# A change to a kernel

A Trainium2 kernel in raw Bass. Each change is traced through the code before it is run; then its result is given, and at the end why.

## The inputs

From the reference program:

~~~python
D_MODEL = 1024
BATCH = 1
SEQ = 256
DEPTH = 2
GRID_W = 64
CTX_LEN = 256
N_MIXERS = 4
HEAD_DIM = 64
ATTN_SCALE = HEAD_DIM ** -0.5
ROPE_THETA = 10000.0
NORM_EPS = 1e-6
Q_BLOCK = 128
N_MOD = 6
DA_HEADS = D_MODEL // (2 * HEAD_DIM)
NA_HEADS = D_MODEL // HEAD_DIM
NA_ROWS_MAX = 8
NA_COLS = 16
LRU_WIDTH = D_MODEL
LRU_BLOCK = 256
LRU_BLOCKS = LRU_WIDTH // LRU_BLOCK
LRU_CONV = 4
LRU_C = 8.0
GQA_Q_HEADS = D_MODEL // HEAD_DIM
GQA_KV_HEADS = GQA_Q_HEADS // 4
D_FF = 4 * D_MODEL
N_FOX = 6
N_DSA = 5
N_SB = 5
N_IDX_HEADS = 8
IDX_DIM = 64
TOPK_MAX = 256
N_MEM = 256
N_CA_HEADS = 4
CA_HEAD_DIM = 128
D_FF_2 = 2816
N_BRANCH = 3
HALF_STEP = 0.5
FGATE_BIAS_OFFSET = 3.0
FOX_W = N_FOX * HEAD_DIM
DSA_W = N_DSA * HEAD_DIM
SB_W = N_SB * HEAD_DIM
CA_W = N_CA_HEADS * CA_HEAD_DIM
IN_SPLITS = (3 * FOX_W, N_FOX, 3 * DSA_W, N_IDX_HEADS * IDX_DIM, IDX_DIM, N_IDX_HEADS, 3 * SB_W, N_BRANCH * D_MODEL)
_drawn_inputs = setup_inputs
def setup_inputs(seed=0):
    out = dict(first_inputs(seed))
    for name, value in second_inputs(seed + 1).items():
        if name != "x":
            out[name + "_2"] = value
    return out
def setup_inputs(seed=0):
    import zlib
    import numpy as np
    out = dict(_drawn_inputs(seed))
    spreads = {}
    factors = {'norm1_g': 6.374,
     'norm2_g': 3.005,
     'a_q_norm_g': 8.0,
     'a_k_norm_g': 8.0,
     'a_lambda_q1': 4.54,
     'a_lambda_k1': 5.833,
     'a_lambda_q2': 4.504,
     'a_lambda_k2': 5.464,
     'a_subln_g': 5.749,
     'b_q_norm_g': 8.0,
     'b_k_norm_g': 8.0,
     'b_rpb': 8.0,
     'ffn1_norm_2': 4.157,
     'mix_norm_2': 2.883,
     'b_fgate_2': 49.704,
     'ca_norm_2': 8.0,
     'mem_norm_2': 8.0,
     'ffn2_norm_2': 5.457,
     'final_norm_2': 7.895}
    for name, (base, spread) in spreads.items():
        noise = np.random.default_rng([zlib.crc32(name.encode()), seed]).standard_normal(out[name].shape)
        drawn = base * np.exp(spread * noise) if base else spread * noise
        out[name] = jnp.asarray(drawn.astype(out[name].dtype))
    for name, factor in factors.items():
        out[name] = (out[name] * factor).astype(out[name].dtype)
    return out
~~~

## The kernel

This version passes the check below. Parts that the changes do not touch are left out, as marked.

~~~python
import math
from contextlib import ExitStack
import numpy as np
import concourse.bass as bass
from concourse import mybir
F32 = mybir.dt.float32
F32R = mybir.dt.float32r
# ... lines 8 to 13 stand in the diff
S = 256
CTX = slice(0, S)
LAT = slice(S, 2 * S)
ALL = slice(0, 2 * S)
DEPTH = 2
HEAD = 64
GRID_W = 64
# ... lines 21 to 27 left out
EPS = 1e-6
DA_HEADS = D // (2 * HEAD)
NA_HEADS = D // HEAD
NA_COLS, NA_ROWS_MAX = 16, 8
RPB_R, RPB_C = 2 * NA_ROWS_MAX - 1, 2 * NA_COLS - 1
N_FOX, N_DSA, N_SB, N_IDX = 6, 5, 5, 8
TOPK = min(256, S // 4)
LAST_Q = HEAD + N_IDX
FOX_W, DSA_W, SB_W = N_FOX * HEAD, N_DSA * HEAD, N_SB * HEAD
# ... lines 37 to 46 left out
CA_SCALE = float(np.float32(P ** -0.5))
LAM_INIT = 0.8 - 0.6 * math.exp(-0.3 * 0)
NEG = -3.0e38
# ... lines 50 to 55 left out
BANKS = 4
# ... lines 57 to 79 left out
    pa = np.zeros((P, P))
# ... lines 81 to 115 left out
LATE_CONST = CONST["minus"][0]
# ... lines 117 to 143 stand in the diff
    def more(self, sem, n=1):
        self.count[sem.name] = self.count.get(sem.name, 0) + n
        return self.count[sem.name]
def units(kind):
    if kind == "diff":
        return [(h, t, 512 if t >= 2 else 256) for h in range(DA_HEADS) for t in (2, 3, 0, 1)]
    if kind == "mem":
        return [(h, t, 256) for h in range(CA_HEADS) for t in range(2)]
# ... lines 152 to 159 stand in the diff
    return h if rest == 0 and 0 <= h < N_SB else None
STICK_STEPS = 2 * (N_SB - 1) + 8
STICK_FROM = 2 * N_FOX
# ... lines 163 to 179 left out
MOD_GROUPS = ((0, FIRST_MOD), (FIRST_MOD, 16), (FIRST_MOD + 16, 16), (FIRST_MOD + 32, 8))
MOD_COPIED = {18: 2, 32: 3}
MOD_FOLDED = {18: 2, 34: 3}
# ... lines 183 to 189 stand in the diff
OUT_SPLITS = (4 * DA_HEADS + 2, 4 * DA_HEADS + 6)
def program(nc, I, out):
    ctx = ExitStack()
    with ctx:
        start = (nc.sbuf_base + 31) // 32 * 32
        here, where = [start], {}
        ctx.enter_context(nc.sbuf_tensor("arena", [P, ARENA // 4], F32))
        def over(name, shape, at, dt=F32):
            where[name] = at
            return nc.alloc_sbuf_tensor_at(name, shape, dt, offset=at)
# ... lines 200 to 205 left out
        def sem(name):
            sems[name] = ctx.enter_context(nc.semaphore(name))
            return sems[name]
        XT = place("XT", [P, KT, 2 * S])
        HTh = place("HTh", [P, KT, 2 * S], F32R)
        HTl = place("HTl", [P, KT, 2 * S], F32R)
        HTf = over("HTf", [P, KT, 2 * S], where["HTh"])
        Oa = over("Oa", [P, KT, 2 * S], where["HTl"])
        BIG = place("BIG", [P, 14336])
# ... lines 215 to 223 left out
        MOD = place("MOD", [P, DEPTH, N_MOD * KT, 2])
        AM = place("AM", [P, 2, KT, 2])
        gq = place("gq", [P, 6])
        lamt = place("lamt", [P, 8])
# ... lines 228 to 230 left out
        XQ = place("XQ", [P, 2, 2 * S])
        T12 = place("T12", [P, 2, S])
        T1, T2 = T12[:, 0, :], T12[:, 1, :]
        NT = T12[:, :, :].rearrange("p a b -> p (a b)")
        Lb = place("Lb", [P, 4, 512])
        Pb = place("Pb", [P, 6, 512])
        PT = place("PT", [P, 2, 512])
        TMP = place("TMP", [P, 2, 512])
        SQ = place("SQ", [P, 2, 512])
        RQ = place("RQ", [P, 2, 512])
        mx = place("mx", [P, 2, 4])
# ... lines 242 to 247 stand in the diff
        top8 = place("top8", [P, 8])
# ... lines 249 to 254 left out
        def C(name):
            a, n = CONST[name]
            return con[:, a:a + n]
# ... lines 258 to 269 left out
        Qa, Ka, Va = big(0, 8, 512), big(4096, 8, 512), big(8192, 4, D)
        Qn = big(0, 8, S)
        bias = [BIG[:, 2048:4096], BIG[:, 12288:14336], HTf[:, 4:8, :], Oa[:, 4:8, :]]
        bias = [(x if c < 2 else x.rearrange("p a b -> p (a b)")).rearrange("p (t h k) -> p t h k", t=2, h=4)
                for c, x in enumerate(bias)]
        FQ, FV = big(0, N_FOX, S), big(1536, 2, FOX_W)
        DQ, DK, DV = big(2304, 3, S), big(3072, 3, S), big(3840, 2, DSA_W)
# ... lines 277 to 285 left out
        Z, ZL = big(4480, 3, 512), big(0, 4, 512)
# ... lines 287 to 294 left out
        def bias_rows(c):
            out = []
            for t in range(2):
                for r in range(2):
                    at = 4 * c * RPB_R * RPB_C + (NA_ROWS_MAX - 1 - 2 * t - r) * RPB_C + NA_COLS - 1
                    for h in range(4):
                        src = bass.AP(tensor=I["b_rpb"].tensor, offset=at + h * RPB_R * RPB_C - (GRID_W - 1),
# ... lines 302 to 305 left out
        def near_pt(s):
            return PT if s % 2 == 0 else SQ
        X_AT, MEM_AT = 8, 0
# ... lines 309 to 319 stand in the diff
        w_split = sem("w_split")
        t_ready = sem("t_ready")
# ... lines 322 to 345 left out
        rr_ready = sem("rr_ready")
# ... lines 347 to 353 stand in the diff
        fb_ready = sem("fb_ready")
# ... lines 355 to 369 left out
        log_ready = sem("log_ready")
# ... lines 371 to 424 left out
        def head_out(w, heads, last=slice(0, HEAD)):
# ... lines 426 to 517 left out
        for name, key in (("norm1", "norm1_g"), ("norm2", "norm2_g"), ("bmod", "b_mod"), ("ffn1", "ffn1_norm_2"),
                          ("mix", "mix_norm_2"), ("ca", "ca_norm_2"), ("mem", "mem_norm_2"), ("ffn2", "ffn2_norm_2"),
                          ("subln", "a_subln_g")):
            put_rows(name, I[key].rearrange("l (k p) -> (l k) p", p=P))
        put_rows("final", I["final_norm_2"].rearrange("(k p) -> k p", p=P))
        for name, key in (("aq", "a_q_norm_g"), ("ak", "a_k_norm_g"), ("bq", "b_q_norm_g"), ("bk", "b_k_norm_g")):
# ... lines 524 to 532 left out
        def _(pe):
            seen = Seen()
            state = {"block": 0, "raw": 0, "split": 0, "used": 0}
            def mm(o, lhsT, rhs, start, stop, full=None):
                m = nc.tensor.matmul(o, lhsT=lhsT, rhs=rhs, start=start, stop=stop)
                if full is not None:
                    m.then_inc(full, 1)
            def turn(o, x, full=None):
                m = nc.tensor.transpose(o, x, C("ident"))
                if full is not None:
                    m.then_inc(full, 1)
# ... lines 544 to 572 left out
            def group(pool, key, o, pairs):
                if pool.taken():
                    pe.wait_ge(pool.free, pool.taken())
                bank = pool.take(key)
                for i, (a, b, ready) in enumerate(pairs):
                    if ready is not None:
                        ready()
                    last = i == len(pairs) - 1
                    mm(o(bank), a, b, i == 0, last, pool.full if last else None)
# ... lines 582 to 601 left out
            def side_by_side(keys, N, tiles, weight, x, tile_ready=lo_ready, between=lambda k: None):
                banks = []
                for pool, key in keys:
                    if pool.taken():
                        pe.wait_ge(pool.free, pool.taken())
# ... lines 607 to 613 stand in the diff
                            m.then_inc(pool.full, 1)
# ... lines 615 to 672 left out
            def modulation(i):
# ... lines 674 to 687 left out
# ... lines 688 to 705 stand in the diff
                        u = i - 2
                        n = todo[u][2] // P
                        pe.wait_ge(pn_ready, seen.more(pn_ready))
                        if A.taken():
                            pe.wait_ge(a_free, A.taken())
                        b = A.take((tag, "T", u))
                        src = Pb[:, u % 3 * 2, :]
                        for t in range(n):
                            turn(b[:, t * P:(t + 1) * P], src[:, t * P:(t + 1) * P], a_full if t == n - 1 else None)
                    if i >= 3:
                        u = i - 3
                        h, qt, nk = todo[u]
                        pe.wait_ge(a_free, A.nth((tag, "T", u)))
# ... lines 719 to 721 left out
                    also(i)
                behind(len(todo) + 2)
# ... lines 724 to 730 stand in the diff
                        pair, t = NEAR_STEPS[s]
                        for m in range(2):
                            if V.taken():
                                pe.wait_ge(v_free, V.taken())
# ... lines 735 to 758 left out
            def first_layer(i):
# ... lines 760 to 796 left out
                for n in range(2, 4):
                    tokens_major(A, ("v", i, n), split_slot(), CTX_TOKS + LAT_TOKS)
                    if i == 0:
                        next_modulation(order + n)
                if i == 0:
# ... lines 802 to 827 stand in the diff
                    near_attention(("att", i))
                    pe.wait_ge(v_free, V.nth((("att", i), "O", len(NEAR_STEPS) - 1)))
                    N, tc = S, LAT
# ... lines 831 to 837 stand in the diff
                    pe.wait_ge(mod_copied, len(MOD_GROUPS))
                    A.width = BANKS
# ... lines 840 to 900 left out
            def mixer(l):
# ... lines 902 to 950 left out
                def gate(j):
# ... lines 952 to 955 left out
# ... lines 956 to 970 stand in the diff
                def mix_rows(h):
                    return slice(0, HEAD) if h == N_FOX + N_DSA - 1 else slice(0, P)
                def branch(br, columns_):
                    at, heads = ((O_AT["fox"], N_FOX), (O_AT["dsa"], N_DSA), (O_AT["sb"], N_SB))[br]
# ... lines 975 to 1009 left out
                def behind(i):
                    if i < 2:
                        index(3 + i)
# ... lines 1013 to 1020 stand in the diff
                for j in range(LATE_GATES, GATE_TILES):
# ... lines 1022 to 1028 left out
            def cross(l):
                mem = quarters(lambda k: MEM_AT + k)
                linear(A, ("ck", l), 0, (0, P), mem, S, True)
                norm(("ca", l), LAT)
# ... lines 1033 to 1039 stand in the diff
                def beside(i):
                    if i < 2:
                        tokens_major(A, ("cv", l, i), split_slot(), [(MEM_AT, t) for t in range(2)])
                    if i == 2:
                        linear(A, ("cq", l), 2, (0, P), hx, S)
                def values(h, t):
# ... lines 1046 to 1052 stand in the diff
            pe.wait_ge(ident_in, 16)
# ... lines 1054 to 1073 left out
        def _(act):
            seen = Seen()
            steps = [0]
            def step(ins):
                steps[0] += 1
                ins.then_inc(act_step, 1)
                act.wait_ge(act_step, steps[0])
            qn_base = [0]
            prepared = [0]
            def prepare(parts=(0, 1)):
                p = prepared[0]
                if p == len(splits):
                    return
                prepared[0] += parts[-1]
                i = splits[p]
                if parts[0] == 0:
                    act.wait_ge(w_ready[i % RING], loaded(i))
                    if p >= SPLIT:
                        full, value = done[splits[p - SPLIT]]
                        act.wait_ge(full, value)
                for half in parts:
                    for rows, a, b in halves_of(i)[half]:
                        ins = nc.scalar.activation(Wh[rows, p % SPLIT, a:b], ring[rows, i % RING, a:b], ACT.Copy)
                    ins.then_inc(w_hi, 1)
            def rounded(hi, t):
                act.wait_ge(t_ready, seen.more(t_ready))
                nc.scalar.activation(hi, t, ACT.Copy).then_inc(hi_ready, 1)
# ... lines 1101 to 1117 left out
            def inverse_root(root, mean, sums, count):
                nc.scalar.activation(root, sums, ACT.Ln, bias=C("eps"), scale=1.0 / count).then_inc(log_ready, 1)
                nc.scalar.activation(mean, sums, ACT.Identity, bias=C("eps"), scale=1.0 / count)
                act.wait_ge(log_ready, seen.more(log_ready))
                nc.scalar.activation(root, root, ACT.Exp, scale=-0.5).then_inc(a_free, 1)
# ... lines 1123 to 1143 left out
            def copy(key, dst, src, scale=1.0, func=ACT.Copy):
                act.wait_ge(a_full, A.nth(key))
                b = A.bank(key)
                nc.scalar.activation(dst, src(b), func, scale=scale).then_inc(a_free, 1)
            def copy_group(g):
# ... lines 1149 to 1152 left out
                nc.scalar.activation(modtwo[:, g % 2, :], mod_sum[:, 0:256], ACT.Copy).then_inc(mod_copied, 1)
            def copy_folded(g):
                act.wait_ge(a_full, A.nth(("modt", g)))
                b = A.bank(("modt", g))
                if g >= 2:
# ... lines 1158 to 1173 stand in the diff
                        n = todo[u][2]
                        copy((tag, "T", u), PT[:, u % 2, 0:n], lambda b: b[:, 0:n])
# ... lines 1176 to 1187 left out
            def first_layer(i):
# ... lines 1189 to 1228 left out
                for n in range(4):
# ... lines 1230 to 1233 left out
                    if i or n < 2:
# ... lines 1235 to 1262 stand in the diff
                    N, tc = S, LAT
# ... lines 1264 to 1369 left out
            def mixer(l):
# ... lines 1371 to 1393 left out
                def stick(step_):
                    h = stick_step(step_, 1)
                    if h is not None:
                        act.wait_ge(v_free, V.nth(("z", l, h)))
                        e = ZL[:, h % 4, :]
                        step(nc.scalar.activation(e, Z[:, h % 3, :], ACT.Abs))
                        step(nc.scalar.activation(e, e, ACT.Exp, scale=-1.0))
                        nc.scalar.activation(e, e, ACT.Ln, bias=C("ones")[:, 0:1]).then_inc(z_log, 1)
                    h = stick_step(step_, 5)
                    if h is not None:
                        act.wait_ge(v_free, V.nth(("za", l, h)))
                        nc.scalar.activation(TMP[:, h % 2, :], ZL[:, h % 4, :], ACT.Exp).then_inc(z_exp, 1)
# ... lines 1406 to 1411 left out
                def beside(i):
# ... lines 1413 to 1415 left out
                        prepare()
# ... lines 1417 to 1423 stand in the diff
                opened(0, KT)
# ... lines 1425 to 1442 left out
            def cross(l):
# ... lines 1444 to 1453 left out
                def beside(i):
# ... lines 1455 to 1457 left out
                        prepare()
# ... lines 1459 to 1465 stand in the diff
                nc.scalar.dma_start(xtok[:, t, :], src[t // 2][:, t % 2, :]).then_inc(tok_in, 16)
            nc.scalar.dma_start(con[:, P:LATE_CONST], I["pack"][:, P:LATE_CONST]).then_inc(const_in, 16)
            act.wait_ge(v_full, V.nth("cond"))
# ... lines 1469 to 1485 left out
        def _(dve):
# ... lines 1487 to 1489 left out
            def step(ins):
                steps[0] += 1
                ins.then_inc(dve_step, 1)
                dve.wait_ge(dve_step, steps[0])
# ... lines 1494 to 1504 left out
            def prepare(parts=(0, 1)):
                p = prepared[0]
                if p == len(splits):
                    return
                prepared[0] += parts[-1]
                i = splits[p]
                for half in parts:
                    dve.wait_ge(w_hi, 2 * p + half + 1)
                    for rows, a, b in halves_of(i)[half]:
                        ins = v.tensor_tensor(Wl[rows, p % SPLIT, a:b], ring[rows, i % RING, a:b],
                                              Wh[rows, p % SPLIT, a:b].bitcast(F32), ALU.subtract)
                    ins.then_inc(w_split, 1)
            def rest(hi, lo, t):
                dve.wait_ge(hi_ready, seen.more(hi_ready))
                v.tensor_tensor(lo, t, hi.bitcast(F32), ALU.subtract).then_inc(lo_ready, 1)
                dve.wait_ge(lo_ready, seen.more(lo_ready))
# ... lines 1521 to 1569 left out
            def newton(r, x, t):
                step(v.scalar_tensor_tensor(t, r, -0.5, r, ALU.mult, ALU.mult))
                step(v.tensor_tensor(t, t, x, ALU.mult))
                step(v.scalar_tensor_tensor(r, t, 1.5, r, ALU.add, ALU.mult))
# ... lines 1574 to 1616 left out
            def residual(keys, factor, tiles=range(KT), per_block=0):
                for k in tiles:
                    dve.wait_ge(v_full, V.nth(keys(k)))
                    b = V.bank(keys(k))
                    v.scalar_tensor_tensor(XT[:, k, LAT], b[:, 0:S], factor, XT[:, k, LAT],
                                           ALU.mult, ALU.add).then_inc(v_free, 1)
                    if per_block and (k + 1) % per_block == 0:
                        prepare()
# ... lines 1625 to 1654 stand in the diff
                        copy_in((tag, "O", i - 3), dst[0], lambda b: b[r, 0:P], *dst[1:])
                    also(i)
            def sub(h):
                return slice(h % 2 * HEAD, h % 2 * HEAD + HEAD)
# ... lines 1659 to 1702 left out
            def first_layer(i):
# ... lines 1704 to 1735 left out
# ... lines 1736 to 1762 stand in the diff
                    near_attention(("att", i))
                    N, tc = S, LAT
# ... lines 1765 to 1864 left out
            def mixer(l):
# ... lines 1866 to 1952 left out
                def mix_mask(h, t, n):
# ... lines 1954 to 1960 stand in the diff
                    prepare()
                dve.wait_ge(a_free, A.nth((("g", l), GATE_TILES - 1)))
# ... lines 1963 to 1967 left out
                    normed_quarters(CTX, lambda k: col("mem", l * KT + k), RM[:, :], MEM_AT, memory_tiles(n))
            def cross(l):
# ... lines 1970 to 1976 stand in the diff
# ... lines 1977 to 2014 left out
        def _(pool):
# ... lines 2016 to 2019 left out
            def step(ins):
                steps[0] += 1
                ins.then_inc(pool_step, 1)
                pool.wait_ge(pool_step, steps[0])
# ... lines 2024 to 2055 left out
            for tile, p0, n, lo, hi, src in row_loads:
                pool.dma_start(rowt[p0:p0 + n, tile, lo:hi], src).then_inc(rows_in, 16)
# ... lines 2058 to 2063 stand in the diff
            for c in range(2):
                for dst, src in bias_rows(c):
                    pool.dma_start(dst, src).then_inc(bias_in, 16)
# ... lines 2067 to 2096 left out
                        nc.gpsimd.tensor_tensor(z, z, C("before"), ALU.mult).then_inc(z_one, 1)
# ... lines 2098 to 2101 left out
                        nc.gpsimd.tensor_tensor(w, w, C("before"), ALU.mult).then_inc(z_att, 1)
# ... lines 2103 to 2154 left out
~~~

## The check

Each version is built for the chip and then run in the instruction-level simulator with its race detector on. The run must end, and the outputs must be finite and agree with the reference within bounds. A version can fail by a data race, a semaphore race, a deadlock, NaN or inf, wrong values, a read of memory that it has not written, or a refusal by the build. The simulator fills memory that was never written with NaN and refuses most reads of bytes that still belong to an earlier tile. The race detector takes semaphore waits and drains, with what follows from them, as order. Queue order serves between TensorE's matmuls and transposes, except in the row-tile case below; on another engine it does not order a compute instruction's write after an earlier compute instruction's read, whatever the distance. It also counts as data races, when nothing orders them, two engines on one PSUM bank and 32-partition quadrant, reads included; two matmuls from different row tiles of one tiling mode into one bank and quadrant; and two Pool instructions in which different Q7 cores both read or both write the same 16 partitions, the cores being counted from each operand's start partition. A wait on an engine's compute instruction covers its earlier compute instructions. Most reads of SBUF or PSUM bytes last written under another tensor's name are refused, padding included.

## Change 1, to the kernel above

~~~diff
--- before.py
+++ after.py
@@ -8,6 +8,7 @@
 I32 = mybir.dt.int32
 ALU = mybir.AluOpType
 ACT = mybir.ActivationFunctionType
+AXIS = mybir.AxisListType
 P = 128
 D = 1024
 KT = D // P
@@ -117,27 +118,36 @@
 class Pool:
     def __init__(self, banks, full, free):
         self.banks, self.full, self.free = banks, full, free
-        self.n, self.emptied, self.where = 0, 0, {}
-        self.width, self.order, self.last = BANKS, [], {}
+        self.n, self.emptied, self.where, self.otherwise = 0, 0, {}, set()
+        self.width, self.order, self.last, self.left_out = BANKS, [], {}, 0
     def following(self):
-        return (self.order[-1] + 1) % self.width if self.order else 0
+        return (self.order[-1] + 1 + self.left_out) % self.width if self.order else 0
+    def even(self):
+        self.left_out = self.following() % 2
     def take(self, key):
         assert key not in self.where, key
         t = self.where[key] = self.n
         self.n += 1
         at = self.following()
         self.order.append(at)
+        self.left_out = 0
         self.last[at] = t
         return self.banks[at]
+    def taken_at(self, key):
+        return self.banks[self.order[self.where[key]]]
     def taken(self):
         return self.last.get(self.following(), -1) + 1
     def nth(self, key):
         return self.where[key] + 1
     def bank(self, key):
         t = self.where[key]
+        while self.emptied in self.otherwise:
+            self.emptied += 1
         assert t == self.emptied, (key, t, self.emptied)
         self.emptied += 1
         return self.banks[self.order[t]]
+    def emptied_otherwise(self, key):
+        self.otherwise.add(self.where[key])
 class Seen:
     def __init__(self):
         self.count = {}
@@ -152,8 +162,8 @@
     return [(h, t, P * (t + 1)) for h in range(N_FOX + N_DSA) for t in range(2)]
 MASK_FROM = 3
 NEAR_STEPS = [(pair, t) for pair in range(NA_HEADS // 2) for t in range(2)]
-def head_norm(i, lag):
-    h, rest = divmod(i - lag, 4)
+def last_unit(i, lag):
+    h, rest = divmod(i - lag - 3, 4)
     return h if rest == 0 and 0 <= h < DA_HEADS else None
 def stick_step(i, lag):
     h, rest = divmod(i - lag, 2)
@@ -183,7 +193,7 @@
 MOD_ADDED = {2: 1, 23: 2, 36: 3}
 def modulation_group(n):
     return next((g, n - first) for g, (first, count) in enumerate(MOD_GROUPS) if first <= n < first + count)
-HEAD_NORM_STEPS = 4 * DA_HEADS + 9
+HEAD_NORM_STEPS = 4 * DA_HEADS + 10
 NORMS = ([("n1", 0), ("n2", 0), ("n1", 1), ("n2", 1), ("nm",)]
          + [key for l in range(DEPTH) for key in ((("f", l, 1), "n"), ("mix", l), ("ca", l), (("f", l, 2), "n"))] + [("fin",)])
 POOLED = [(("f", l, which), "n") for l in range(DEPTH) for which in (1, 2)] + [("fin",)]
@@ -242,6 +252,12 @@
         nm = place("nm", [P, 2, 2])
         rs = place("rs", [P, 3, 2])
         rr = place("rr", [P, 3, 2])
+        scalars = where["Lb"] + 4 * 2 * 512
+        lsum = over("lsum", [P, 3, 2, 4], scalars)
+        osum = over("osum", [P, 3, 4], scalars + 96)
+        omean = over("omean", [P, 2, 4], scalars + 160)
+        oroot = over("oroot", [P, 2, 4], scalars + 192)
+        otmp = over("otmp", [P, 4], scalars + 224)
         score = XQ
         nkeep = RQ[:, 1, :].rearrange("p (t k) -> p t k", k=S)
         work = RQ[:, 0, 0:S]
@@ -309,11 +325,13 @@
         O_AT = {"fox": 0, "dsa": 3, "sb": 6, "near": 0, "mem": 0}
         M_AT = (9, 10, 11, 12, 13, 14, 15, 8)
         pa = [ctx.enter_context(nc.psum_tensor(f"pa{i}", [P, 512], F32)) for i in range(BANKS)]
-        pv = [ctx.enter_context(nc.psum_tensor(f"pv{i}", [P, 512], F32)) for i in range(BANKS)]
+        pairs_ = [ctx.enter_context(nc.psum_tensor(f"pv{i}", [P, 2, 512], F32)) for i in range(BANKS // 2)]
+        pv = [pairs_[i // 2][:, i % 2, :] for i in range(BANKS)]
         a_full, a_free = sem("a_full"), sem("a_free")
         v_full, v_free = sem("v_full"), sem("v_free")
         A, V = Pool(pa, a_full, a_free), Pool(pv, v_full, v_free)
         mod_sum = pa[BANKS - 1]
+        O_BANK = pa[BANKS - 2]
         w_ready = [sem(f"w_ready{i}") for i in range(RING)]
         w_used = sem("w_used")
         w_hi = sem("w_hi")
@@ -347,7 +365,15 @@
         dv_ready = sem("dv_ready")
         p_ready = sem("p_ready")
         pn_ready = sem("pn_ready")
-        o_sq = sem("o_sq")
+        mx_ready = sem("mx_ready")
+        o_full = sem("o_full")
+        o_free = sem("o_free")
+        os_ready = sem("os_ready")
+        om_ready = sem("om_ready")
+        or_ready = sem("or_ready")
+        rn_ready = sem("rn_ready")
+        on_ready = sem("on_ready")
+        oh_ready = sem("oh_ready")
         lam_p = sem("lam_p")
         lam_e = sem("lam_e")
         pos_in = sem("pos_in")
@@ -607,7 +633,8 @@
                     banks.append(pool.take(key))
                 for k in range(tiles):
                     between(k)
-                    pe.wait_ge(tile_ready, seen.more(tile_ready))
+                    if tile_ready is not None:
+                        pe.wait_ge(tile_ready, seen.more(tile_ready))
                     for j, (pool, key) in enumerate(keys):
                         m = passes(banks[j][:, 0:N], weight(k, j), x(k), k == 0, k == tiles - 1)
                         if k == tiles - 1:
@@ -688,18 +715,63 @@
                 fold_group(0)
             def next_modulation(n):
                 modulation_block(FIRST_MOD + n)
-            def attention(tag, kind, todo, scores, values, dv, o_rows, also=lambda i: None, behind=lambda i: None):
+            def diff_attention(tag, todo, behind):
+                A.width = 2
+                V.even()
+                def outputs_turned(i):
+                    h = last_unit(i, 9)
+                    if h is not None:
+                        pe.wait_ge(on_ready, h + 1)
+                        if A.taken():
+                            pe.wait_ge(a_free, A.taken())
+                        b = A.take((tag, "OT", h))
+                        for t in range(4):
+                            turn(b[:, t * P:(t + 1) * P], Oa[:, h, t * P:(t + 1) * P], a_full if t == 3 else None)
                 for i in range(len(todo) + 3):
                     if i < len(todo):
-                        for m in range(2 if kind == "diff" else 1):
-                            pairs = scores(*todo[i], m)
+                        h, t, n = todo[i]
+                        for m in range(2):
+                            r = slice(m * HEAD, (m + 1) * HEAD)
                             if V.taken():
                                 pe.wait_ge(v_free, V.taken())
-                            b = V.take((tag, "S", i, m))
-                            for j, (q, k, *where) in enumerate(pairs):
-                                last = j == len(pairs) - 1
-                                mm(b[:, where[0] if where else slice(0, todo[i][2])], q, k, j == 0, last,
-                                   v_full if last else None)
+                            mm(V.take((tag, "S", i, m))[:, 0:n], Qa[r, h, t * P:(t + 1) * P], Ka[r, h, 0:n], True, True, v_full)
+                            V.emptied_otherwise((tag, "S", i, m))
+                    if i:
+                        behind(i - 1)
+                    if 0 <= i - 2 < len(todo):
+                        u = i - 2
+                        pe.wait_ge(pn_ready, seen.more(pn_ready))
+                        if A.taken():
+                            pe.wait_ge(a_free, A.taken())
+                        b = A.take((tag, "T", u))
+                        for k in range(todo[u][2] // P):
+                            turn(b[:, k * P:(k + 1) * P], Pb[:, u % 3 * 2, k * P:(k + 1) * P],
+                                 a_full if k == todo[u][2] // P - 1 else None)
+                    if i >= 3:
+                        u = i - 3
+                        h, t, n = todo[u]
+                        pe.wait_ge(a_free, A.nth((tag, "T", u)))
+                        if u:
+                            pe.wait_ge(o_free, u)
+                        for k in range(n // P):
+                            mm(O_BANK[:, 0:P], PT[:, u % 2, k * P:(k + 1) * P], Va[:, k, h * P:(h + 1) * P],
+                               k == 0, k == n // P - 1, o_full if k == n // P - 1 else None)
+                    outputs_turned(i)
+                behind(len(todo) + 2)
+                def rest_turned():
+                    for i in range(len(todo) + 3, HEAD_NORM_STEPS + 3):
+                        outputs_turned(i)
+                return rest_turned
+            def attention(tag, todo, scores, values, o_rows, also=lambda i: None, behind=lambda i: None):
+                for i in range(len(todo) + 3):
+                    if i < len(todo):
+                        pairs = scores(*todo[i])
+                        if V.taken():
+                            pe.wait_ge(v_free, V.taken())
+                        b = V.take((tag, "S", i))
+                        for j, (q, k) in enumerate(pairs):
+                            last = j == len(pairs) - 1
+                            mm(b[:, 0:todo[i][2]], q, k, j == 0, last, v_full if last else None)
                     if i:
                         behind(i - 1)
                     if 0 <= i - 2 < len(todo):
@@ -724,7 +796,7 @@
             def sub(h):
                 return slice(h % 2 * HEAD, h % 2 * HEAD + HEAD)
             def plain_scores(q, k):
-                return lambda h, t, n, m: [(q[sub(h), h // 2, t * P:(t + 1) * P], k[sub(h), h // 2, 0:n])]
+                return lambda h, t, n: [(q[sub(h), h // 2, t * P:(t + 1) * P], k[sub(h), h // 2, 0:n])]
             def near_attention(tag):
                 for s in range(len(NEAR_STEPS) + 3):
                     if s < len(NEAR_STEPS):
@@ -802,26 +874,21 @@
                     pe.wait_ge(q_ready, seen.more(q_ready, order))
                     todo = units("diff")
                     pe.wait_ge(a_free, A.nth((("v", i, 3), 3)))
-                    def head_sums(step_):
-                        h = head_norm(step_, 8)
-                        if h is not None:
-                            pe.wait_ge(o_sq, seen.more(o_sq))
-                            group(A, ("os", i, h), lambda b: b[:, 0:512], [(C("ones")[:, 0:P], SQ[:, h % 2, :], None)])
+                    def modulated(step_):
                         n = modulation_step(step_)
                         if n is not None:
                             next_modulation(n)
                         if step_ in MOD_FOLDED:
                             fold_group(MOD_FOLDED[step_])
-                    attention(("att", i), "diff", todo,
-                              lambda h, t, n, m: [(Qa[m * HEAD:(m + 1) * HEAD, h, t * P:(t + 1) * P],
-                                                   Ka[m * HEAD:(m + 1) * HEAD, h, 0:n])],
-                              lambda h, t: Va[:, t, h * P:(h + 1) * P], P, lambda h: slice(0, P), behind=head_sums)
+                    rest_turned = diff_attention(("att", i), todo, modulated)
+                    for step_ in range(len(todo) + 3, HEAD_NORM_STEPS):
+                        modulated(step_)
                     N, tc = 512, ALL
                     src = ht(ALL)
-                    def last_sums(k):
+                    def head_done(k):
                         if k == 4:
-                            for step_ in range(len(todo) + 3, HEAD_NORM_STEPS):
-                                head_sums(step_)
+                            rest_turned()
+                        pe.wait_ge(a_free, A.nth((("att", i), "OT", k)))
                 else:
                     pe.wait_ge(qn_ready, seen.more(qn_ready, order))
                     pe.wait_ge(a_free, A.nth((("v", i, 3), 3)))
@@ -831,7 +898,7 @@
                     src = quarters(lambda k: O_AT["near"] + k)
                 for n in range(4):
                     if n == 0 and i == 0:
-                        linear(V, ("o", i), 0, (0, P), src, N, True, between=last_sums)
+                        linear(V, ("o", i), 0, (0, P), src, N, True, tile_ready=None, between=head_done)
                     else:
                         linear(V, ("o", i), 2 * n, (0, P), src, N)
                 if i == 0:
@@ -956,15 +1023,15 @@
                     group3(A, (("g", l), j), lambda b: b[:, 0:S], [((wh[:, k, c:c + P], wl[:, k, c:c + P]), hx(k)) for k in range(KT)])
                     if j % 2:
                         used(A, (("g", l), j))
-                def fox_scores(h, t, n, m):
+                def fox_scores(h, t, n):
                     return [(FQ[:, h, t * P:(t + 1) * P], FK[:, h, 0:n])]
-                def mix_scores(h, t, n, m):
+                def mix_scores(h, t, n):
                     if h < N_FOX:
-                        return fox_scores(h, t, n, m)
+                        return fox_scores(h, t, n)
                     h -= N_FOX
                     if h < N_DSA - 1:
                         return [(DQw[:, h, t * P:(t + 1) * P], DK[:, h // 2, 0:n])]
-                    return plain_scores(DQ, DK)(h, t, n, m)
+                    return plain_scores(DQ, DK)(h, t, n)
                 def mix_values(h, t):
                     x, h, last = (FV, h, False) if h < N_FOX else (DV, h - N_FOX, h == N_FOX + N_DSA - 1)
                     return x[:, t, h * HEAD:(h + 1) * HEAD] if last else x[:, t, h // 2 * P:(h // 2 + 1) * P]
@@ -1013,8 +1080,8 @@
                     if gate_tile(i) is not None:
                         gate(gate_tile(i))
                 pe.wait_ge(pads_ready, 1 if l == 0 else 2)
-                attention(("mix", l, "att"), "mix", units("mix"), mix_scores, mix_values, HEAD,
-                          mix_rows, lambda i: stick(i - STICK_FROM), behind)
+                attention(("mix", l, "att"), units("mix"), mix_scores, mix_values, mix_rows,
+                          lambda i: stick(i - STICK_FROM), behind)
                 for i in range(len(units("mix")) + 3, MIX_STEPS):
                     stick(i - STICK_FROM)
                     behind(i)
@@ -1033,7 +1100,7 @@
                 linear(A, ("ck", l), 2, (0, P), mem, S)
                 linear(A, ("cq", l), 0, (0, P), hx, S, True)
                 pe.wait_ge(a_free, A.nth((("cq", l), 1)))
-                def scores(h, t, n, m):
+                def scores(h, t, n):
                     if (h, t) == (2, 0):
                         pe.wait_ge(a_free, A.nth((("cq", l), 3)))
                     return [(CQ[:, h, t * P:(t + 1) * P], CK[:, h, 0:n])]
@@ -1046,7 +1113,7 @@
                     if t == 0:
                         pe.wait_ge(a_free, A.nth((("cv", l, h // 2), 1)))
                     return CV[:, t, h * P:(h + 1) * P]
-                attention(("mem", l), "mem", units("mem"), scores, values, P, lambda h: slice(0, P), behind=beside)
+                attention(("mem", l), units("mem"), scores, values, lambda h: slice(0, P), behind=beside)
                 pe.wait_ge(v_free, V.nth((("mem", l), "O", len(units("mem")) - 1)))
                 for n in range(2):
                     linear(V, ("co", l), 4 * n, (0, P, 2 * P, 3 * P), quarters(lambda k: O_AT["mem"] + k), S)
@@ -1158,16 +1225,50 @@
                     act.wait_ge(mod_added, g - 1)
                 n = 2 * MOD_GROUPS[g][1]
                 nc.scalar.activation(modt[:, g % 2, 0:2 * n], b[:, 0:2 * n], ACT.Copy).then_inc(a_free, 1)
-            def attention(tag, kind, todo, also=lambda i: None, after=lambda i: None):
-                maps = 2 if kind == "diff" else 1
+            def diff_attention(tag, todo, also):
+                for i in range(HEAD_NORM_STEPS + 3):
+                    if i < len(todo):
+                        h, t, n = todo[i]
+                        act.wait_ge(mx_ready, i + 1)
+                        for m in range(2):
+                            nc.scalar.activation(Pb[:, i % 3 * 2 + m, 0:n], V.taken_at((tag, "S", i, m))[:, 0:n], ACT.Exp,
+                                                 bias=nm[:, i % 2, m:m + 1], scale=1.0,
+                                                 accum_out=lsum[:, h % 3, m, t:t + 1]).then_inc(v_free, 1)
+                    also(i)
+                    if 0 <= i - 2 < len(todo):
+                        u = i - 2
+                        n = todo[u][2]
+                        if u >= 1 and last_unit(i - 1, 9) is not None:
+                            act.wait_ge(a_free, A.nth((tag, "OT", last_unit(i - 1, 9))))
+                        copy((tag, "T", u), PT[:, u % 2, 0:n], lambda b: b[:, 0:n])
+                    if 0 <= i - 4 < len(todo):
+                        u = i - 4
+                        h, t, _ = todo[u]
+                        act.wait_ge(o_free, u + 1)
+                        if u >= 2:
+                            act.wait_ge(os_ready, u - 1)
+                        nc.scalar.activation(SQ[:, u % 2, 0:P], Oa[:, h, t * P:(t + 1) * P], ACT.Square,
+                                             accum_out=osum[:, h % 3, t:t + 1]).then_inc(os_ready, 1)
+                    h = last_unit(i, 6)
+                    if h is not None:
+                        act.wait_ge(om_ready, h + 1)
+                        x = oroot[:, h % 2, :]
+                        nc.scalar.activation(x, omean[:, h % 2, :], ACT.Ln).then_inc(log_ready, 1)
+                        act.wait_ge(log_ready, seen.more(log_ready))
+                        nc.scalar.activation(x, x, ACT.Exp, scale=-0.5).then_inc(or_ready, 1)
+                    h = last_unit(i, 9)
+                    if h is not None:
+                        act.wait_ge(a_full, A.nth((tag, "OT", h)))
+                        b = A.bank((tag, "OT", h))
+                        nc.scalar.activation(HTh[:, h, :], b[:, 0:512], ACT.Copy, scale=gq[:, 4:5]).then_inc(oh_ready, 1)
+            def attention(tag, todo, also=lambda i: None, after=lambda i: None):
                 for i in range(len(todo) + 2):
                     if i < len(todo):
                         n = todo[i][2]
-                        for m in range(maps):
-                            act.wait_ge(v_free, V.nth((tag, "S", i, m)))
-                            nc.scalar.activation(Pb[:, i % 3 * 2 + m, 0:n], Lb[:, i % 2 * 2 + m, 0:n], ACT.Exp,
-                                                 bias=nm[:, i % 2, m:m + 1], scale=-1.0,
-                                                 accum_out=rs[:, i % 3, m:m + 1]).then_inc(p_ready, 1)
+                        act.wait_ge(v_free, V.nth((tag, "S", i)))
+                        nc.scalar.activation(Pb[:, i % 3 * 2, 0:n], Lb[:, i % 2 * 2, 0:n], ACT.Exp,
+                                             bias=nm[:, i % 2, 0:1], scale=-1.0,
+                                             accum_out=rs[:, i % 3, 0:1]).then_inc(p_ready, 1)
                     also(i)
                     if i >= 2:
                         u = i - 2
@@ -1235,28 +1336,14 @@
                         prepare()
                 if i == 0:
                     todo = units("diff")
-                    def head_norms(step_):
-                        h = head_norm(step_, 7)
-                        if h is not None:
-                            act.wait_ge(v_free, V.nth((("att", i), "O", 4 * h + 3)))
-                            nc.scalar.activation(SQ[:, h % 2, :], Oa[:, h, :], ACT.Square).then_inc(o_sq, 1)
-                        h = head_norm(step_, 9)
-                        if h is not None:
-                            act.wait_ge(a_full, A.nth(("os", i, h)))
-                            b = A.bank(("os", i, h))
-                            inverse_root(RQ[:, h % 2, :], XQ[:, h % 2, :], b[:, 0:512], P)
+                    def modulated(step_):
                         if step_ - 1 in MOD_FOLDED:
                             copy_folded(MOD_FOLDED[step_ - 1])
                         if step_ in MOD_COPIED:
                             copy_group(MOD_COPIED[step_])
                         if step_ in OUT_SPLITS:
                             prepare()
-                        h = head_norm(step_, 11)
-                        if h is not None:
-                            rounded(HTh[:, h, :], TMP[:, h % 2, :])
-                    attention(("att", i), "diff", todo, head_norms)
-                    for step_ in range(len(todo) + 2, HEAD_NORM_STEPS):
-                        head_norms(step_)
+                    diff_attention(("att", i), todo, modulated)
                     N, tc = 512, ALL
                 else:
                     near_attention(("att", i))
@@ -1417,7 +1504,7 @@
                 def opened(a, b):
                     act.wait_ge(a_free, A.nth((("g", l), b - 1)))
                     nc.scalar.activation(G[:, a:b, :], G[:, a:b, :], ACT.Sigmoid).then_inc(g_ready, 1)
-                attention(("mix", l, "att"), "mix", units("mix"), gate_of, beside)
+                attention(("mix", l, "att"), units("mix"), gate_of, beside)
                 for i in range(len(units("mix")) + 2, MIX_STEPS + 1):
                     gate_of(i)
                     beside(i)
@@ -1459,7 +1546,7 @@
                     if i == 3:
                         queries((2, 3))
                 queries((0, 1))
-                attention(("mem", l), "mem", units("mem"), beside)
+                attention(("mem", l), units("mem"), beside)
                 scaled_block(("co", l))
             src = [I[x][0].rearrange("(t p) d -> p t d", p=P) for x in ("ctx", "x")]
             for t in range(4):
@@ -1625,30 +1712,67 @@
             def zeros(n):
                 z = C("zero")
                 return bass.AP(tensor=z.tensor, offset=z.offset, ap=[list(z.ap[0]), [0, n]])
-            def attention(tag, kind, todo, mask, scale, o_dst, also=lambda i: None):
-                maps = 2 if kind == "diff" else 1
+            def diff_attention(tag, todo, also):
+                for i in range(HEAD_NORM_STEPS + 3):
+                    if i < len(todo):
+                        n = todo[i][2]
+                        dve.wait_ge(v_full, V.nth((tag, "S", i, 1)))
+                        at = V.order[V.where[(tag, "S", i, 0)]]
+                        v.tensor_reduce(nm[:, i % 2, :], pairs_[at // 2][:, :, 0:n], axis=AXIS.X, op=ALU.max,
+                                        negate=True).then_inc(mx_ready, 1)
+                    if 0 <= i - 1 < len(todo):
+                        u = i - 1
+                        h, t, n = todo[u]
+                        dve.wait_ge(v_free, V.nth((tag, "S", u, 1)))
+                        l1, l2, c = lsum[:, h % 3, 0, t:t + 1], lsum[:, h % 3, 1, t:t + 1], rr[:, u % 3, 1:2]
+                        step(v.reciprocal(rr[:, u % 3, 0:1], l2))
+                        step(v.scalar_tensor_tensor(c, l1, lamt[:, 5:6], rr[:, u % 3, 0:1], ALU.mult, ALU.mult))
+                        p0 = Pb[:, u % 3 * 2, 0:n]
+                        v.scalar_tensor_tensor(p0, Pb[:, u % 3 * 2 + 1, 0:n], c, p0, ALU.mult, ALU.add).then_inc(pn_ready, 1)
+                    h = last_unit(i, 10)
+                    if h is not None:
+                        dve.wait_ge(oh_ready, h + 1)
+                        b = A.taken_at((tag, "OT", h))
+                        v.scalar_tensor_tensor(HTl[:, h, :], b[:, 0:512], gq[:, 4:5], HTh[:, h, :].bitcast(F32),
+                                               ALU.mult, ALU.subtract).then_inc(a_free, 1)
+                    if 0 <= i - 3 < len(todo):
+                        u = i - 3
+                        h, t, _ = todo[u]
+                        dve.wait_ge(o_full, u + 1)
+                        v.tensor_copy(Oa[:, h, t * P:(t + 1) * P], O_BANK[:, 0:P]).then_inc(o_free, 1)
+                    h = last_unit(i, 5)
+                    if h is not None:
+                        l1 = lsum[:, h % 3, 0, :]
+                        if h:
+                            dve.wait_ge(rn_ready, h)
+                        step(v.scalar_tensor_tensor(otmp[:, :], l1, EPS, l1, ALU.mult, ALU.mult))
+                        dve.wait_ge(os_ready, 4 * h + 4)
+                        v.scalar_tensor_tensor(omean[:, h % 2, :], osum[:, h % 3, :], 1.0 / P, otmp[:, :],
+                                               ALU.mult, ALU.add).then_inc(om_ready, 1)
+                    h = last_unit(i, 7)
+                    if h is not None:
+                        dve.wait_ge(or_ready, h + 1)
+                        x, r = omean[:, h % 2, :], oroot[:, h % 2, :]
+                        step(v.scalar_tensor_tensor(otmp[:, :], r, -0.5, r, ALU.mult, ALU.mult))
+                        step(v.tensor_tensor(otmp[:, :], otmp[:, :], x, ALU.mult))
+                        v.scalar_tensor_tensor(r, otmp[:, :], 1.5, r, ALU.add, ALU.mult).then_inc(rn_ready, 1)
+                    also(i)
+            def attention(tag, todo, mask, scale, o_dst, also=lambda i: None):
                 for i in range(len(todo) + 3):
                     if i < len(todo):
                         n = todo[i][2]
-                        for m in range(maps):
-                            key = (tag, "S", i, m)
-                            dve.wait_ge(v_full, V.nth(key))
-                            b = V.bank(key)
-                            v.tensor_tensor_reduce(Lb[:, i % 2 * 2 + m, 0:n], b[:, 0:n], mask(*todo[i]), -scale, -NEG,
-                                                   ALU.add, ALU.min, nm[:, i % 2, m:m + 1]).then_inc(v_free, 1)
+                        key = (tag, "S", i)
+                        dve.wait_ge(v_full, V.nth(key))
+                        b = V.bank(key)
+                        v.tensor_tensor_reduce(Lb[:, i % 2 * 2, 0:n], b[:, 0:n], mask(*todo[i]), -scale, -NEG,
+                                               ALU.add, ALU.min, nm[:, i % 2, 0:1]).then_inc(v_free, 1)
                     if 0 <= i - 1 < len(todo):
                         u = i - 1
                         n = todo[u][2]
-                        dve.wait_ge(p_ready, seen.more(p_ready, maps))
-                        step(v.reciprocal(rr[:, u % 3, 0:maps], rs[:, u % 3, 0:maps]))
+                        dve.wait_ge(p_ready, seen.more(p_ready))
+                        step(v.reciprocal(rr[:, u % 3, 0:1], rs[:, u % 3, 0:1]))
                         p0 = Pb[:, u % 3 * 2, 0:n]
-                        if maps == 1:
-                            v.tensor_scalar(p0, p0, rr[:, u % 3, 0:1], None, ALU.mult).then_inc(pn_ready, 1)
-                        else:
-                            step(v.tensor_tensor(rr[:, u % 3, 1:2], rr[:, u % 3, 1:2], lamt[:, 5:6], ALU.mult))
-                            step(v.tensor_scalar(p0, p0, rr[:, u % 3, 0:1], None, ALU.mult))
-                            v.scalar_tensor_tensor(p0, Pb[:, u % 3 * 2 + 1, 0:n], rr[:, u % 3, 1:2], p0,
-                                                   ALU.mult, ALU.add).then_inc(pn_ready, 1)
+                        v.tensor_scalar(p0, p0, rr[:, u % 3, 0:1], None, ALU.mult).then_inc(pn_ready, 1)
                     if i >= 3:
                         h, t, _ = todo[i - 3]
                         r, *dst = o_dst(h, t)
@@ -1736,27 +1860,12 @@
                 if i == 0:
                     todo = units("diff")
                     mixing_factor()
-                    def head_norms(step_):
+                    def modulated(step_):
                         if step_ in MOD_ADDED:
                             add_group(MOD_ADDED[step_])
-                        if step_ == OUT_SPLITS[0]:
+                        if step_ in (OUT_SPLITS[0], HEAD_NORM_STEPS - 1):
                             prepare()
-                        h = head_norm(step_, 10)
-                        if h is not None:
-                            r = RQ[:, h % 2, :]
-                            dve.wait_ge(a_free, A.nth(("os", i, h)))
-                            newton(r, XQ[:, h % 2, :], NT)
-                            v.scalar_tensor_tensor(TMP[:, h % 2, :], Oa[:, h, :], gq[:, 4:5], r, ALU.mult, ALU.mult)\
-                             .then_inc(t_ready, 1)
-                        h = head_norm(step_, 12)
-                        if h is not None:
-                            rest(HTh[:, h, :], HTl[:, h, :], TMP[:, h % 2, :])
-                        if step_ == HEAD_NORM_STEPS - 1:
-                            prepare()
-                    attention(("att", i), "diff", todo, lambda h, t, n: zeros(n), 1.0,
-                              lambda h, t: (slice(0, P), Oa[:, h, t * P:(t + 1) * P]), head_norms)
-                    for step_ in range(len(todo) + 3, HEAD_NORM_STEPS):
-                        head_norms(step_)
+                    diff_attention(("att", i), todo, modulated)
                     gains(0, 1)
                     N, tc = 512, ALL
                 else:
@@ -1954,7 +2063,7 @@
                     return C("ncausal")[:, t * S:t * S + n] if h < N_FOX else nkeep[:, t, 0:n]
                 def mix_place(h, t):
                     return two_heads(O_AT["fox"])(h, t) if h < N_FOX else two_heads(O_AT["dsa"])(h - N_FOX, t)
-                attention(("mix", l, "att"), "mix", units("mix"), mix_mask, 1.0, mix_place, beside)
+                attention(("mix", l, "att"), units("mix"), mix_mask, 1.0, mix_place, beside)
                 for i in range(len(units("mix")) + 3, MIX_STEPS + 1):
                     beside(i)
                 for _ in range((GATE_TILES - LATE_GATES) // 2):
@@ -1970,7 +2079,7 @@
                 prepare()
                 norm(("ca", l), "ca", l * KT)
                 prepare()
-                attention(("mem", l), "mem", units("mem"), lambda h, t, n: zeros(n), CA_SCALE,
+                attention(("mem", l), units("mem"), lambda h, t, n: zeros(n), CA_SCALE,
                           lambda h, t: (slice(0, P),) + tuple(quarter(x, O_AT["mem"] + h)[:, t * P:(t + 1) * P]
                                                               for x in (HTh, HTl)),
                           lambda i: prepare() if i < 4 else None)
@@ -2058,6 +2167,12 @@
             for j, name in enumerate(("a_lambda_q1", "a_lambda_k1", "a_lambda_q2", "a_lambda_k2")):
                 pool.dma_start(lamv[:, j, :], spread(I[name], [[1, HEAD]])).then_inc(small_in, 16)
             pool.dma_start(bfg[:, :, :], spread(I["b_fgate_2"], [[N_FOX, DEPTH], [1, N_FOX]])).then_inc(small_in, 16)
+            for h in range(DA_HEADS):
+                r = oroot[:, h % 2, :]
+                pool.wait_ge(rn_ready, h + 1)
+                each = bass.AP(tensor=r.tensor, offset=r.offset, ap=[list(r.ap[0]), [1, 4], [0, P]])
+                o = Oa[:, h, :].rearrange("p (t d) -> p t d", d=P)
+                nc.gpsimd.tensor_tensor(o, o, each, ALU.mult).then_inc(on_ready, 1)
             pool.wait_ge(const_late, 16)
             pool.wait_ge(v_free, V.nth((("dn", 0, FF1 // P // CHUNK - 1), KT - 1)))
             context_norm()
~~~

### Trace

1. Hunks in order.
- Imports and `Pool`: `AXIS`; `left_out`/`even()` skips a bank; `otherwise` lets `bank()` skip entries; `taken_at`.
- `last_unit(i, lag)`: `h` when `i = lag + 3 + 4h`. `HEAD_NORM_STEPS` becomes 42.
- SBUF: `lsum, osum, omean, oroot, otmp` laid over `Lb` from byte 4096.
- PSUM: `pv` becomes views of two two-bank tensors; `O_BANK = pa[2]`.
- Semaphores: nine added, `o_sq` removed.
- TensorE: `side_by_side` takes `tile_ready=None`; new `diff_attention`; `head_done`; `attention` loses `kind`, `m`.
- ScalarE and VectorE: `diff_attention` with max, exp, row norm, transposed output.
- Pool: eight multiplications of `Oa` by `oroot`.

2. Space. `lsum` is 3·2·4·4 = 96 bytes, `osum` 48 at +96, `omean` 32 at +160, `oroot` 32 at +192, `otmp` 16 at +224. None overlap, and all lie inside `Lb[:, 2, :]`. The new path does not use `Lb`. Each `lsum[:, h%3, 0, :]` and `osum[:, h%3, :]` has all four columns written, t = 2, 3, 0, 1, before the whole row is read. PSUM is 4 + 2·2 = 8 banks, as before.

3. Can a score pair straddle the two-bank tensors? `V.even()` sets `left_out` to 1 if the next bank is odd, so S(0,0) is even, S(0,1) odd, then the other pair. Nothing printed in the attention takes another V entry. `v.tensor_reduce(nm[:, i % 2, :], pairs_[at // 2][:, :, 0:n], ...)` has one PSUM input of shape [P, 2, n] and output [P, 2]; the Trainium skill's errata page allows one instruction to read several PSUM banks.

4. Bank conflicts on V. VectorE waits for S(i,1), which covers S(i,0). ScalarE waits `mx_ready, i + 1` before reading the same banks, so the two reads are ordered. TensorE writes S(i+2,0) after `v_free` reaches S(i,0), raised by the exp that followed the max. The two maps use different row tiles (0:64, 64:128), always in different banks. Ordered.

5. Bank 2. Before attention A may have used it, but O(0) waits `a_free` for T(0), whose count includes every earlier A entry. Later O(u) waits `o_free, u`; VectorE copies after `o_full, u + 1`. With `A.width = 2`, T, OT and modt use banks 0 and 1; mod_sum is bank 3. When A widens again, TensorE has waited for OT(7), released by VectorE after its copy of O(31) at i = 34.

6. `a_free` now has two incrementing engines; can a count be met by the wrong release? Order around h = 0: T10 and OT0 at i = 12, T11 at 13. ScalarE copies T10, reads OT0, raises `oh_ready`; VectorE releases OT0 at 13. ScalarE at 13 waits `a_free` for OT0 before copying T11, as `last_unit(12, 9)` is 0. The folds come at ScalarE steps 19 and 35; OT steps are 12, 16, ..., 40, so neither directly follows one. OT5 at 32 is closed by T31 at 33. OT6 and OT7 are both VectorE's, in order. No crossing count.

7. `A.bank` order. TensorE fold 2 comes in `behind(18)` at i = 19, before T17; ScalarE's `also(19)` precedes T17. Fold 3 comes after T31 and OT5, before OT6; ScalarE takes it at 35, OT6 at 36. The assertion holds. `otherwise` is filled while TensorE is traced, ahead of VectorE's V.bank calls.

8. Deadlock around h = 0. VectorE i = 8 needs four squares, the last at ScalarE i = 7, which needs O(3), copied at VectorE i = 6. ScalarE 9 makes the root, VectorE 10 refines it, Pool multiplies, TensorE 12 transposes, ScalarE 12 rounds, VectorE 13 subtracts. At TensorE 14, T12 reuses OT0's bank, freed at VectorE 13, which needs only S(13), exp 12 and `oh_ready`. No cycle.
For the tail, TensorE is inside the first output linear; its split comes from step 34 on both engines. `head_done(4)` issues OT6 and OT7, needing VectorE only to step 38; releases come at 37 and 41. VectorE's second split at 41 follows the OT7 release. TensorE's extra `modulated(41)` depends on `modulation_step`, which is left out.

9. Reuse of SBUF.
- Pb slot: exp(i) overwrites T(i-3)'s source; ScalarE waited `a_full` for it at i-1.
- PT: copy T(u) waits for T(u), issued after O(u-2).
- `nm`: VectorE at i-1 waited for exp(i-2).
- `lsum`: row h is reused at exp(4h+12), behind `mx_ready` of VectorE 4h+12; the read was at 4h+8.
- `rr`: the next unit's `step` covers the earlier combination.
- `otmp`: lag 7 follows `or_ready`, and the next lag 5 waits `rn_ready, h`.
- `oroot`: head h is written at ScalarE 9+4h; Pool's h-2 read was covered at 4+4h through `on_ready`, then OT.
- `omean`: the head h-2 reads were stepped or ended by `or_ready`.
- SQ: `os_ready, u - 1` orders the rewrite.

10. Oa shares bytes with HTl. Pool's in-place write follows all copies and squares of head h through `rn_ready`. TensorE reads `Oa[:, h]` after `on_ready`; ScalarE's OT read, then `oh_ready`, precede VectorE's full write of `HTl[:, h, :]`. Output matmuls read HTh and HTl after `a_free` OT(k), which replaces `lo_ready` and covers both. Removed `t_ready`, `hi_ready` and `lo_ready` increments go with their waits.

11. Values. Probabilities are exp1 + (l1·lamt/l2)·exp2, or l1 times the old ones. The norm uses osum/128 + EPS·l1², so l1 cancels exactly in formula. O is now [query, d] with PT as stationary, summed on the free axis and transposed back, so `gq[:, 4:5]` is per d as before. The Newton step matches `newton`. HTl is b·gq − HTh.

12. Legality. Pool touches only SBUF. VectorE's HTl write has one PSUM tensor and one SBUF tensor. `ACT.Copy` has `scale=gq[:, 4:5]`; the ScalarE page allows a per-partition pointer scale, though Copy gets its own operand handling, not spelled out. `linear(..., tile_ready=None)` relies on a definition left out. gq's writer is also left out; ScalarE arrives after `mx_ready`.

13. Pool order. The loop stands before the wait on `("dn", 0, ...)`, a later phase, and after DMA issues. It waits solely on `rn_ready`, so nothing circular.

14. Weighing. No printed line yields a fault. The riskiest new access is the OT bank shared by ScalarE and VectorE with a shared `a_free`; `act.wait_ge(a_free, A.nth((tag, "OT", last_unit(i - 1, 9))))` and `oh_ready` close it. Residual doubt lies in unseen `linear` and builder handling of Copy with a pointer scale. A pass is forecast.

Verdict before the run: it passes the check (chance of passing: 77 in 100).

### Result

The version passed the check. It also gave the right result on a Trainium2 chip.

## Why change 1 passed

A near version failed with a data race:

~~~text
PsumBankConflict: PSUM bank conflict (core 0): PE WRITE(pa2) and the earlier DVE READ(pa2) both use PSUM bank 2, partitions 0-31, and nothing orders them: the earlier instruction is DVE instruction #220 and engine PE is only synchronized with DVE instructions through #219.
Prior Instruction I-24350 : DVE TensorCopy wait:S[o_full]>=1 out=[dt.float32@Oa_53_set+256:[[4096, 128], [1, 128]]] in=[dt.float32@pa2_set+256:[[512, 128], [1, 128]]]  update:S[o_free]++1
[cut]
~~~

From that version to this one:

~~~diff
--- before.py
+++ after.py
@@ -752,8 +752,8 @@
                         h, t, n = todo[u]
                         pe.wait_ge(a_free, A.nth((tag, "T", u)))
-                        if u >= 4:
-                            pe.wait_ge(o_free, u - 3)
+                        if u:
+                            pe.wait_ge(o_free, u)
                         for k in range(n // P):
-                            mm(O_BANK[:, t * P:(t + 1) * P], PT[:, u % 2, k * P:(k + 1) * P], Va[:, k, h * P:(h + 1) * P],
+                            mm(O_BANK[:, 0:P], PT[:, u % 2, k * P:(k + 1) * P], Va[:, k, h * P:(h + 1) * P],
                                k == 0, k == n // P - 1, o_full if k == n // P - 1 else None)
                     outputs_turned(i)
@@ -1246,4 +1246,6 @@
                         h, t, _ = todo[u]
                         act.wait_ge(o_free, u + 1)
+                        if u >= 2:
+                            act.wait_ge(os_ready, u - 1)
                         nc.scalar.activation(SQ[:, u % 2, 0:P], Oa[:, h, t * P:(t + 1) * P], ACT.Square,
                                              accum_out=osum[:, h % 3, t:t + 1]).then_inc(os_ready, 1)
@@ -1738,8 +1740,10 @@
                         h, t, _ = todo[u]
                         dve.wait_ge(o_full, u + 1)
-                        v.tensor_copy(Oa[:, h, t * P:(t + 1) * P], O_BANK[:, t * P:(t + 1) * P]).then_inc(o_free, 1)
+                        v.tensor_copy(Oa[:, h, t * P:(t + 1) * P], O_BANK[:, 0:P]).then_inc(o_free, 1)
                     h = last_unit(i, 5)
                     if h is not None:
                         l1 = lsum[:, h % 3, 0, :]
+                        if h:
+                            dve.wait_ge(rn_ready, h)
                         step(v.scalar_tensor_tensor(otmp[:, :], l1, EPS, l1, ALU.mult, ALU.mult))
                         dve.wait_ge(os_ready, 4 * h + 4)
~~~

The near version broke at bank 2, `O_BANK = pa[BANKS - 2]`. TensorE writes each unit's output there, and VectorE copies it out one unit at a time.

In the near version the four `t` blocks had their own columns, and TensorE waited only `if u >= 4` for `o_free, u - 3`. Units 1 to 3 therefore had no wait on `o_free`, and later units did not wait for the copy just before them. The message shows the result: the `TensorCopy` with `wait:S[o_full]>=1` reads `pa2_set+256`, which is `t * P` for t = 2, the first unit. TensorE was synchronized only through VectorE instruction #219, and the copy is #220. The conflicting write is likely unit 1's; the message does not name it.

Disjoint columns do not help. The rule, in the message and in the Trainium skill's PSUM page, goes by bank and 32-partition quadrant.

The passing version has `if u: pe.wait_ge(o_free, u)`. Each `tensor_copy(...)` from `O_BANK[:, 0:P]` increments `o_free` on completion, so output u starts only after copy u - 1 has ended, while `o_full` orders the copy after the write. With that wait, reusing columns 0:P is safe. The diff also adds waits on `os_ready` and `rn_ready`, which order the reuse of `SQ` and `otmp`; the message does not concern them. No chip result is given for the near version.

The trace in hindsight. The forecast held for the real reason. Step 5 decides it: "Later O(u) waits `o_free, u`; VectorE copies after `o_full, u + 1`" is the order the near version lacked. Step 9 also covers the reuse of `otmp`, whose first lag 5 write for a new head waits `rn_ready, h`.

Step 14 names the OT bank as riskiest; the near version's run shows bank 2 is where it broke.

The result settles the open doubts on `linear` with `tile_ready=None`, on Copy with a pointer scale and on the writer of `gq`, in steps 12 and 14, and on the extra `modulated(41)` in step 8. Except for Copy, which rested on how the build handles it, those rested on left-out lines.

To carry over. When a PSUM bank receives successive matmul outputs that another engine copies out, check that each new write waits for the previous copy's completion, even if the two use different columns, because conflicts go by bank and 32-partition quadrant.
